# A change to a kernel

A Trainium2 kernel in raw Bass. Each change is traced through the code before it is run; then its result is given, and at the end why.

## The inputs

From the reference program:

~~~python
D_MODEL = 2048
BATCH = 1
SEQ = 256
DEPTH = 1
MEM_LEN = 256
EPS = 1e-6
NSA_HEADS = 8
NSA_KV_GROUPS = 2
NSA_HPG = NSA_HEADS // NSA_KV_GROUPS
HEAD_DIM = 128
CMP_BLOCK = 32
CMP_STRIDE = 16
CMP_HIDDEN = 256
SEL_BLOCK = 64
SEL_TOPK = 16
SEL_LOCAL = 2
FORCE_SCORE = 1e4
WINDOW = 512
WIN_QBLOCK = 128
SEL_QCHUNK = 32
RET_HEADS = 4
RET_QK_DIM = 128
RET_V_DIM = 256
RET_CHUNK = 128
MEM_HEADS = 4
MEM_HEAD_DIM = 256
REL_BUCKETS = 32
REL_MAX_DIST = 128
D_FF = 5632
CONV_WIDTH = 3
NSA_Q = NSA_HEADS * HEAD_DIM
NSA_KV = 3 * 2 * NSA_KV_GROUPS * HEAD_DIM
NSA_GATES = 3 * NSA_HEADS
RET_QK = RET_HEADS * RET_QK_DIM
RET_V = RET_HEADS * RET_V_DIM
MEM_Q = MEM_HEADS * MEM_HEAD_DIM
N_BRANCH = 3
BRANCH_GATES = N_BRANCH * D_MODEL
SPLITS = (NSA_Q, NSA_KV, NSA_GATES, RET_QK, RET_QK, RET_V, RET_V, MEM_Q, BRANCH_GATES)
IN_COLS = NSA_Q + NSA_KV + NSA_GATES + 2 * RET_QK + 2 * RET_V + MEM_Q + BRANCH_GATES
kernel_name = 'hybrid_nsa_retention_memory_block'
def setup_inputs(seed: int = 0) -> dict:
    key = jax.random.key(seed)
    ks = jax.random.split(key, 26)
    f32 = jnp.float32
    def nrm(k, shape, scale):
        return jax.random.normal(k, shape, f32) * scale
    def gain(k):
        return 1.0 + 0.05 * jax.random.normal(k, (DEPTH, D_MODEL), f32)
    flat_cmp = CMP_BLOCK * HEAD_DIM
    return {
        'x': nrm(ks[0], (BATCH, SEQ, D_MODEL), 1.0),
        'mem': nrm(ks[1], (BATCH, MEM_LEN, D_MODEL), 1.0),
        'w_in': nrm(ks[2], (DEPTH, D_MODEL, IN_COLS), D_MODEL ** -0.5),
        'cmp_pe_k': nrm(ks[3], (DEPTH, CMP_BLOCK, HEAD_DIM), 0.5),
        'cmp_w1_k': nrm(ks[4], (DEPTH, flat_cmp, CMP_HIDDEN), flat_cmp ** -0.5),
        'cmp_w2_k': nrm(ks[5], (DEPTH, CMP_HIDDEN, HEAD_DIM), CMP_HIDDEN ** -0.5),
        'cmp_pe_v': nrm(ks[6], (DEPTH, CMP_BLOCK, HEAD_DIM), 0.5),
        'cmp_w1_v': nrm(ks[7], (DEPTH, flat_cmp, CMP_HIDDEN), flat_cmp ** -0.5),
        'cmp_w2_v': nrm(ks[8], (DEPTH, CMP_HIDDEN, HEAD_DIM), CMP_HIDDEN ** -0.5),
        'rel_bias': nrm(ks[9], (REL_BUCKETS, NSA_HEADS), 0.5),
        'w_mem_kv': nrm(ks[10], (DEPTH, D_MODEL, 2 * MEM_Q), D_MODEL ** -0.5),
        'w_br_nsa': nrm(ks[11], (DEPTH, NSA_Q, D_MODEL), NSA_Q ** -0.5),
        'w_br_ret': nrm(ks[12], (DEPTH, RET_V, D_MODEL), RET_V ** -0.5),
        'w_br_mem': nrm(ks[13], (DEPTH, MEM_Q, D_MODEL), MEM_Q ** -0.5),
        'w_o': nrm(ks[14], (DEPTH, D_MODEL, D_MODEL), D_MODEL ** -0.5),
        'w_up': nrm(ks[15], (DEPTH, D_MODEL, 2 * D_FF), D_MODEL ** -0.5),
        'conv_w': nrm(ks[16], (DEPTH, CONV_WIDTH, 2 * D_FF), CONV_WIDTH ** -0.5),
        'conv_b': nrm(ks[17], (DEPTH, 2 * D_FF), 0.01),
        'w_down': nrm(ks[18], (DEPTH, D_FF, D_MODEL), D_FF ** -0.5),
        'g_pre_mix': gain(ks[19]),
        'g_post_mix': gain(ks[20]),
        'g_mem': gain(ks[21]),
        'g_pre_ffn': gain(ks[22]),
        'g_post_ffn': gain(ks[23]),
    }
def setup_inputs(seed=0):
    import zlib
    import numpy as np
    out = dict(_drawn_inputs(seed))
    spreads = {}
    factors = {'conv_b': 7.031,
     'g_mem': 5.878,
     'cmp_pe_k': 8.0,
     'cmp_w1_k': 5.173,
     'cmp_w2_k': 5.051,
     'rel_bias': 3.609}
    for name, (base, spread) in spreads.items():
        noise = np.random.default_rng([zlib.crc32(name.encode()), seed]).standard_normal(out[name].shape)
        drawn = base * np.exp(spread * noise) if base else spread * noise
        out[name] = __import__('jax').numpy.asarray(drawn.astype(out[name].dtype))
    for name, factor in factors.items():
        out[name] = (out[name] * factor).astype(out[name].dtype)
    return out
~~~

## The kernel

This version passes the check below. Parts that the changes do not touch are left out, as marked.

~~~python
import math
from contextlib import ExitStack
import numpy as np
import concourse.bass as bass
from concourse import mybir
F32 = mybir.dt.float32
F32R = mybir.dt.float32r
ACT = mybir.ActivationFunctionType
ALU = mybir.AluOpType
AX = mybir.AxisListType
P = 128
S = 256
D = 2048
KT = D // P
TT = S // P
# ... lines 16 to 18 left out
HEADS, GROUPS, DH = 8, 2, 128
# ... lines 20 to 23 left out
RH, RDK, RDV = 4, 128, 256
MH, MD = 4, 256
FF = 5632
# ... lines 27 to 29 left out
STEPS = FF // 512
# ... lines 31 to 43 left out
Q0, G0 = {}, {}
_q = _g = 0
for _n, _a, _b in PHASES:
    Q0[_n], G0[_n] = _q, _g
    _q, _g = _q + _a, _g + _b
QUADS = _q
A_X, A_M = 0, 4096
A_MQ, A_MK, A_MV = 0, 2048, 4096
A_NQ = 6144
A_KC, A_VC, A_KS, A_VS, A_KW, A_VW = (8192 + 512 * n for n in range(6))
A_RQ, A_RK, A_RV, A_RG = 0, 1024, 4096, 6144
A_MERGED, A_GATE = 0, 8192
NSA_P = [(768, NC0), (0, P), (P, P), (768 + NC0, NC), (2 * P, S), (2 * P + S, S)]
W_P, W_PT, W_CT, W_QS = 0, 792, 1560, 1816
W_MP, W_MPT, W_MS, W_MVS = 0, 512, 1024, 1536
W_QR, W_RT, W_IN, W_YB = 0, 512, 1024, 1408
W_RGT = 2048
# ... lines 61 to 67 stand in the diff
        self.eng, self.sem, self.n, self.base = eng, sem, 0, 0
    def add(self, ins):
        ins.then_inc(self.sem, 1)
        self.n += 1
    def wait(self):
        self.eng.wait_ge(self.sem, self.base + self.n)
# ... lines 74 to 76 left out
    def enter(self, i, per):
        self.start = self.n
        self.base, self.n = self.start + per * i, 0
    def leave(self, trips, per):
        assert self.n == per, (self.n, per)
        self.base, self.n = 0, self.start + trips * per
def build(nc, x, mem, w_in, cmp_pe_k, cmp_w1_k, cmp_w2_k, cmp_pe_v, cmp_w1_v, cmp_w2_v, rel_bias,
# ... lines 84 to 86 left out
    with ctx:
        def sb(name, shape, dt=F32):
            return ctx.enter_context(nc.sbuf_tensor(name, shape, dt))
        def sem(name):
            return ctx.enter_context(nc.semaphore(name))
        h_hi, h_lo = (sb(n, [P, KT, S], F32R) for n in ("h_hi", "h_lo"))
        m_hi, m_lo = (sb(n, [P, KT, S], F32R) for n in ("m_hi", "m_lo"))
        r_hi, r_lo = (sb(n, [P, 8 * S + P], F32R) for n in ("r_hi", "r_lo"))
        wraw = sb("wraw", [P, 4, CK, GW])
        whi, wlo = (sb(n, [P, 4, CK, GW], F32R) for n in ("whi", "wlo"))
        arena = sb("arena", [P, 12288])
        tables = sb("tables", [P, 2048])
        work = sb("work", [P, 2560])
        eye = sb("eye", [P, P])
# ... lines 101 to 113 left out
        ps = [ctx.enter_context(nc.psum_tensor(f"bank{i}", [P, 512], F32)) for i in range(8)]
        loaded = [sem(f"loaded{c}") for c in range(4)]
        hi_done, lo_done = sem("hi_done"), sem("lo_done")
        pe_done = sem("pe_done")
        evac = [sem(f"evac{b}") for b in range(2)]
        dch, ach, pch = sem("vector_chain"), sem("scalar_chain"), sem("pool_chain")
        s_x = [sem(f"x_in{n}") for n in range(2 * TT)]
# ... lines 121 to 123 left out
        s_ssq, s_var, s_rstd, s_xn = sem("ssq"), sem("var"), sem("rstd"), sem("xn")
        s_tr, s_trh, s_trl = sem("transposed"), sem("tile_hi"), sem("tile_lo")
        s_half = sem("half_const")
        s_vt, s_ve, s_neg, s_wide = sem("vectors_transposed"), sem("vectors_out"), sem("masked_row"), sem("bias_columns")
        s_rb, s_rbc, s_scr, s_tab, s_tab2 = sem("bias_row"), sem("bias_row_out"), sem("bias_stored"), sem("bias_in"), sem("ret_in")
# ... lines 129 to 140 stand in the diff
        s_sq, s_pad, s_gsc = sem("group_squares"), sem("pads"), sem("gain_used")
        s_gtt, s_hn, s_htt, s_hcp = sem("gates_transposed"), sem("hidden"), sem("hidden_transposed"), sem("hidden_copied")
        s_x2 = sem("x2")
        s_y, s_gelu, s_prod, s_ah, s_al = sem("conv_tap2"), sem("gelu"), sem("prod"), sem("act_hi"), sem("act_lo")
        s_f0, s_dn = sem("f_zero"), sem("down_out")
        s_fin, s_out = sem("final"), sem("out_stored")
        block = ctx.enter_context(nc.Block())
        X = arena[:, A_X:A_X + 4096].rearrange("p (t n) -> p t n", t=TT)
        M = arena[:, A_M:A_M + 4096].rearrange("p (t n) -> p t n", t=TT)
        GP = tables[:, :]
        half = st[:, 60:61]
        def bank(g, t=None):
            b = ps[g][:, :].rearrange("p (t n) -> p t n", t=TT)
            return b if t is None else b[:, t, :]
# ... lines 155 to 158 left out
        def up_group(s):
            return 2 * s + G0["up0"] // 2
# ... lines 161 to 165 left out
        def _(sp):
            def quad(q, src):
                for c in range(4):
                    if q:
                        sp.wait_ge(lo_done, 4 * (q - 1) + c + 1)
                    sp.dma_start(wraw[:, c], src(c)).then_inc(loaded[c], 16)
# ... lines 172 to 184 left out
            def quarters(dst, src, sems):
                for n in range(2 * TT):
                    sp.dma_start(piece(dst, n), src[0, (n % 2) * P:(n % 2 + 1) * P, 1024 * (n // 2):1024 * (n // 2 + 1)]).then_inc(sems[n], 16)
# ... lines 188 to 226 left out
            for n, (b, w) in enumerate(((2, w_br_mem), (0, w_br_nsa), (1, w_br_ret))):
                loop(Q0[f"bg{n}"], 4, 2, cols(w_in, C_BG + b * D))
                if n == 1:
                    sp.wait_ge(r_d, RH)
                    sp.dma_start(GP, g_post_mix.to_broadcast([P, D])).then_inc(s_gpost, 16)
                def pairs(i):
                    at = [sp.snap(4 * GW * i + GW * j) for j in range(4)]
                    return [lambda c, j=j: rows(w, 4 * (c % 2), at[2 * j + c // 2]) for j in range(2)]
# ... lines 235 to 243 stand in the diff
            def down(r0):
                w = w_down[0, bass.ds(r0, 512), :].rearrange("(k p) n -> p k n", p=P)
                return [lambda c, j=j: w[:, :, (4 * j + c) * GW:(4 * j + c + 1) * GW] for j in range(2)]
# ... lines 247 to 262 left out
        def _(pool):
# ... lines 264 to 270 left out
            def rstd(n):
                pool.wait_ge(s_var, n + 1)
                nc.gpsimd.tensor_tensor(st[:, 4:6], st[:, 2:4], half.to_broadcast([P, 2]), ALU.pow).then_inc(s_rstd, 1)
            rstd(0)
# ... lines 275 to 293 stand in the diff
            nc.gpsimd.memset(arena[:, A_M:A_M + 4096], 0.0).then_inc(s_f0, 1)
            rstd(4)
        @block.scalar
        def _(act):
            def hi(q, c):
                act.wait_ge(loaded[c], 16 * q + 16)
                if not (isinstance(q, int) and q == 0):
                    act.wait_ge(pe_done, 4 * q + (c - 3))
                nc.scalar.activation(whi[:, c], wraw[:, c], ACT.Copy).then_inc(hi_done, 1)
            def ahead(q, chunks=range(4)):
                for c in chunks:
                    hi(q + 1, c)
# ... lines 306 to 309 left out
            def squares(n, src, sems):
                if n >= 2:
                    act.wait_ge(s_var, n - 1)
                for k in range(2 * TT):
# ... lines 314 to 331 stand in the diff
            nc.scalar.activation(wgh[:, 0:24 * KT], wgr[:, :, :].rearrange("p k n -> p (k n)"), ACT.Copy).then_inc(s_wgh, 1)
# ... lines 333 to 365 left out
            for g, ph in enumerate(("rqk", "rv")):
                with act.Fori(0, 2) as i:
                    for j in range(2):
# ... lines 369 to 377 left out
                        nc.scalar.activation(work[0:NC, W_CT + P:W_CT + 2 * P], ps[5][0:NC, 384:512], ACT.Copy).then_inc(a_ta, 1)
                        ahead(q, NSA_AFTER)
                        act.wait_ge(a_o, h + 1)
# ... lines 381 to 389 stand in the diff
                    act.wait_ge(evac[b], G0[f"bg{n}"] // 2)
                if n == 0:
                    with act.Fori(0, 2) as i:
# ... lines 393 to 402 stand in the diff
                        ahead(2 * i + (q0 + k))
                        nc.scalar.activation(arena[:, bass.ds(1024 * i + (A_GATE + 512 * k), 512)], ps[j][:, :],
                                             ACT.Tanh, scale=0.5).then_inc(evac[j], 1)
                if n < 2:
                    plain(Q0[f"br{n}"], 2)
            with act.Fori(0, 2) as i:
                for j in range(2):
                    for b in range(2):
# ... lines 411 to 413 left out
                        nc.scalar.activation(m_hi[:, bass.ds(2 * k, 2), :].rearrange("p k s -> p (k s)"),
                                             arena[:, bass.ds(512 * k + A_MERGED, 512)], ACT.Copy, scale=0.5).then_inc(s_mgh, 1)
# ... lines 416 to 426 stand in the diff
                for n in range(4):
                    a, j = n // 2, n % 2
                    ahead(q + n)
                    if not (isinstance(s, int) and a == 0):
                        act.wait_ge(s_prod, 2 * s + a)
                    for t in range(2):
                        col = 4 * s + (44 * j + 2 * a + t)
                        e = nc.scalar.activation(work[:, W_Y + 512 * j + S * t:W_Y + 512 * j + S * (t + 1)], bank(j, t),
                                                 ACT.Identity, bias=conv[:, 3, bass.ds(col, 1)], scale=conv[:, 2, bass.ds(col, 1)])
                    e.then_inc(s_y, 1)
# ... lines 437 to 456 stand in the diff
                                             accum_out=sq[:, 0, t, g:g + 1])
                e.then_inc(s_sq, 1)
        @block.vector
        def _(dve):
# ... lines 461 to 464 left out
            dve.sem_inc(s_dn, 4)
            def lo(q, c):
                dve.wait_ge(hi_done, 4 * q + (c + 1))
                V.tensor_tensor(wlo[:, c], wraw[:, c], whi[:, c].bitcast(F32), ALU.subtract).then_inc(lo_done, 1)
# ... lines 469 to 494 stand in the diff
                                                   dst_hi[:, k + u, :].bitcast(F32), ALU.mult, ALU.subtract)
                    e.then_inc(s_trl, 1)
            dve.wait_ge(s_vt, 1)
# ... lines 498 to 508 stand in the diff
                            ALU.subtract).then_inc(s_wgl, 1)
            dve.wait_ge(s_oh, 32)
# ... lines 511 to 517 stand in the diff
            V.tensor_copy(peT[:, :, :].rearrange("p a n -> p (a n)"), ps[3][:, 0:64]).then_inc(s_ve, 1)
            for h in range(HEADS):
                dve.wait_ge(s_vt, 3 + h)
# ... lines 521 to 532 stand in the diff
                ch.enter(i, 2)
                for j in range(2):
# ... lines 535 to 543 left out
                    e.then_inc(m_p, 1)
# ... lines 545 to 558 stand in the diff
            dve.wait_ge(s_ve, 2)
            for n, src in enumerate((A_KC, A_VC)):
                base = arena[:, src:src + 512]
# ... lines 562 to 565 left out
                e.then_inc(s_bk, 1)
# ... lines 567 to 573 stand in the diff
                ahead(Q0["cmp"] + 2 * n + 1)
                b = (G0["cmp"] + n) % 2
                dve.wait_ge(s_ht, n + 1)
# ... lines 577 to 583 stand in the diff
                    V.tensor_copy(hid[:, :, :, :].rearrange("p a t n -> p (a t n)"), ps[7][:, 0:8 * CS]).then_inc(s_hcp, 1)
# ... lines 585 to 591 left out
            for g, (ph, base) in enumerate((("rqk", A_RQ), ("rv", A_RV))):
                with dve.Fori(0, 2) as i:
                    ch.enter(i, NSA_LINKS * 2)
                    for j in range(2):
# ... lines 596 to 606 left out
                        ch.add(V.tensor_reduce(st[:, 10:12], p1, AX.X, ALU.max))
# ... lines 608 to 614 stand in the diff
                        ch.link(V.tensor_tensor(st[:, 18:24].rearrange("p (t b) -> p t b", t=TT), st[:, 18:24].rearrange("p (t b) -> p t b", t=TT),
                                                sig[:, :, :].rearrange("p t (b h) -> p t b h", b=3)[:, :, :, bass.ds(h, 1)].squeeze(), ALU.mult))
                        for n, (o, w) in enumerate(NSA_P):
# ... lines 618 to 652 stand in the diff
                    V.tensor_tensor(work[:, W_IN:W_IN + S], ps[3][:, 0:S], tables[:, bass.ds(S * r + 1024, S)], ALU.mult)
                    V.tensor_tensor(work[:, W_IN + S:W_IN + S + P], ps[3][:, S:S + P], tables[:, bass.ds(S * r + 1024, P)],
                                    ALU.mult).then_inc(r_d, 1)
# ... lines 656 to 677 left out
            for n in range(3):
                q0 = Q0[f"bg{n}"] + (4 if n == 0 else 0)
                with dve.Fori(0, 2 if n == 0 else 4) as i:
                    for j in range(2):
                        ahead(2 * i + (q0 + j))
# ... lines 683 to 718 stand in the diff
            dve.sem_inc(s_gsc, 1)
            def post(dst, k, done):
                V.scalar_tensor_tensor(piece(dst, k), piece(M, k), st[:, 4 + k % 2:5 + k % 2], piece(X, k), ALU.mult, ALU.add).then_inc(done, 1)
# ... lines 722 to 727 left out
            def up_quads(q, s):
                for n in range(4):
                    a, j = n // 2, n % 2
                    ahead(q + n)
                    dve.wait_ge(s_y, 4 * s + (n + 1))
                    for tap in (1, 0):
                        for t in range(2):
                            d = 2 - tap
                            y = work[:, W_Y + 512 * j + S * t + d:W_Y + 512 * j + S * (t + 1)]
                            e = V.scalar_tensor_tensor(y, bank(j, t)[:, 0:S - d], conv[:, tap, bass.ds(4 * s + (44 * j + 2 * a + t), 1)], y,
                                                       ALU.mult, ALU.add)
                            if tap:
                                ch.add(e)
                        if tap:
                            ch.wait()
                    e.then_inc(evac[j], 1)
                    if j:
                        dve.wait_ge(s_gelu, 2 * s + (a + 1))
                        dve.wait_ge(evac[1], up_group(s) + a + 1)
                        if not isinstance(s, int):
# ... lines 748 to 774 stand in the diff
                f = M[:, :, GW * g:GW * (g + 1)]
                ch.add(V.tensor_tensor(f, f, GP[:, GW * g:GW * (g + 1)].unsqueeze(1).to_broadcast([P, TT, GW]), ALU.mult))
            for g in range(8):
                if g < 4:
                    ahead(Q0["dn"], (g,))
# ... lines 780 to 787 stand in the diff
        def _(pe):
            T = nc.tensor
            def chunk_t(q, c, b, hi_, lo_, k0, first, last, n=S):
# ... lines 791 to 800 left out
            def chunk_n(q, c, b, hi_, lo_, k0, first, last):
                pe.wait_ge(lo_done, 4 * q + (c + 1))
                for k in range(CK):
                    for t in range(TT):
                        xh, xl = hi_(k0 + k)[:, t * P:(t + 1) * P], lo_(k0 + k)[:, t * P:(t + 1) * P]
                        wh, wl = whi[:, c, k, :], wlo[:, c, k, :]
                        o = bank(b, t)
                        T.matmul(o, xh, wh, start=first and k == 0 and t == 0, stop=False, skip_group_check=True)
                        T.matmul(o, xh, wl, start=False, stop=False, skip_group_check=True)
                        e = T.matmul(o, xl, wh, start=False, stop=last and k == CK - 1, skip_group_check=True)
                e.then_inc(pe_done, 1)
# ... lines 812 to 822 left out
            def quad(chunk, q, b, before, x_, between={}, tiles_ready=None):
                if -1 in between:
                    between[-1]()
# ... lines 826 to 832 stand in the diff
            def quads(chunk, ph, trips, x_, k=0):
# ... lines 834 to 848 stand in the diff
            pe.wait_ge(s_rows, 48)
# ... lines 850 to 857 stand in the diff
                T.transpose(ps[2][:, 88 * k:88 * (k + 1)], work[0:88, P * (1 + k):P * (2 + k)], eye[0:88, 0:88])
# ... lines 859 to 875 left out
            for t in range(TT):
# ... lines 877 to 886 stand in the diff
            with pe.Fori(0, 2) as i:
# ... lines 888 to 894 stand in the diff
                        for t in range(TT):
# ... lines 896 to 899 left out
                    def transposes():
                        pe.wait_ge(m_p, m + 1)
                        for u in range(TT):
                            for t in range(TT):
                                e = T.transpose(bank(4, u)[:, t * P:(t + 1) * P], work[:, W_MP + S * t + P * u:W_MP + S * t + P * (u + 1)], eye[:, :])
# ... lines 905 to 910 stand in the diff
                                e = T.matmul(bank(6, d), work[:, W_MVS + S * u + P * d:W_MVS + S * u + P * (d + 1)],
                                             work[:, W_MPT + S * u:W_MPT + S * (u + 1)], start=u == 0, stop=u == 1)
                        e.then_inc(m_o, 1)
# ... lines 914 to 1023 left out
            for n, y in enumerate((YM, YA, YR)):
# ... lines 1025 to 1030 left out
                with pe.Fori(0, 2) as i:
                    for j in range(2):
                        for c in range(4):
# ... lines 1034 to 1057 stand in the diff
    for d in range(P // 2):
        rot[d + P // 2, d] = -1.0
# ... lines 1060 to 1073 left out
    scale = RDK ** -0.5
    parts = [cos, cos * scale, sin, sin * scale]
# ... lines 1076 to 1094 left out
~~~

## The check

Each version is built for the chip and then run in the instruction-level simulator with its race detector on. The run must end, and the outputs must be finite and agree with the reference within bounds. A version can fail by a data race, a semaphore race, a deadlock, NaN or inf, wrong values, a read of memory that it has not written, or a refusal by the build. The simulator fills memory that was never written with NaN and refuses most reads of bytes that still belong to an earlier tile. The race detector takes semaphore waits and drains, with what follows from them, as order. Queue order serves between TensorE's matmuls and transposes, except in the row-tile case below; on another engine it does not order a compute instruction's write after an earlier compute instruction's read, whatever the distance. It also counts as data races, when nothing orders them, two engines on one PSUM bank and 32-partition quadrant, reads included; two matmuls from different row tiles of one tiling mode into one bank and quadrant; and two Pool instructions in which different Q7 cores both read or both write the same 16 partitions, the cores being counted from each operand's start partition. A wait on an engine's compute instruction covers its earlier compute instructions. Most reads of SBUF or PSUM bytes last written under another tensor's name are refused, padding included.

## Change 1, to the kernel above

~~~diff
--- before.py
+++ after.py
@@ -61,7 +61,7 @@
 W_RB = 1408
 W_SIG, W_HID = 0, 0
 W_Y, W_PROD, W_TMP = 0, 1024, 0
-NSA_LINKS, RET_LINKS = 11, 8
+NSA_LINKS, RET_LINKS = 11, 7
 NSA_BEFORE, NSA_AFTER = (0, 1, 2), (3,)
 class Chain:
     def __init__(self, eng, sem):
@@ -129,12 +129,12 @@
         s_wgh, s_wgl, s_gp, s_gt, s_sig = sem("wg_hi"), sem("wg_lo"), sem("gate_ps"), sem("gate_tanh"), sem("gate_sig")
         s_bk, s_bkh, s_bkl = sem("blocks"), sem("blocks_hi"), sem("blocks_lo")
         s_ht, s_hid, s_kc, s_kce = sem("hid_tanh"), sem("hid"), sem("kc_ps"), sem("kc_out")
-        m_st, m_s, m_nm, m_ex, m_p, m_t, m_te, m_o, m_h, m_l = (sem("mem_" + n) for n in (
-            "staged", "scores", "max", "exp", "probs", "transposed", "pt", "out", "hi", "lo"))
+        m_qst, m_vst, m_s, m_nm, m_ex, m_p, m_t, m_te, m_o, m_h, m_l = (sem("mem_" + n) for n in (
+            "queries_staged", "values_staged", "scores", "max", "exp", "probs", "transposed", "pt", "out", "hi", "lo"))
         a_st, a_s, a_nm, a_ex, a_p, a_t, a_ta, a_tv, a_o, a_h, a_l = (sem("nsa_" + n) for n in (
             "staged", "scores", "max", "exp", "probs", "transposed", "pt_win", "pt_sel", "out", "hi", "lo"))
-        r_r, r_q, r_i, r_d, r_o, r_v, r_rs, r_y, r_t, r_h, r_l = (sem("ret_" + n) for n in (
-            "rotated", "qk", "inner", "decayed", "out", "var", "rstd", "y", "transposed", "hi", "lo"))
+        r_c, r_r, r_q, r_i, r_d, r_o, r_v, r_rs, r_y, r_t, r_h, r_l = (sem("ret_" + n) for n in (
+            "cosines", "rotated", "qk", "inner", "decayed", "out", "var", "rstd", "y", "transposed", "hi", "lo"))
         s_rgt, s_stats = sem("rg_tanh"), sem("stats_made")
         s_mg, s_mgh, s_mgl = sem("merged"), sem("merged_hi"), sem("merged_lo")
         s_gpost = sem("gpost_in")
@@ -235,9 +235,8 @@
                 loop(Q0[f"br{n}"], 2, 2, pairs)
             for n in range(2):
                 quad(Q0["wo"] + n, lambda c: rows(w_o, 4 * c, GW * n))
-                if n == 0:
-                    sp.wait_ge(s_mgl, KT // 2)
-                    quarters(X, x, s_x)
+            sp.wait_ge(s_mgl, KT // 2)
+            quarters(X, x, s_x)
             loop(Q0["wo"] + 2, 3, 2, cols(w_o, 2 * GW))
             def up_col(n):
                 return (n // 2) * GW + (n % 2) * FF
@@ -275,19 +274,43 @@
             rstd(1)
             pool.wait_ge(s_scr, 16)
             for b in range(2):
+                pool.wait_ge(evac[b], G0["mk"] // 2)
+            nc.gpsimd.tensor_copy(work[:, W_MS:W_MS + 512], arena[:, A_MQ:A_MQ + 512]).then_inc(m_qst, 1)
+            for b in range(2):
                 pool.wait_ge(evac[b], G0["nq"] // 2)
-            with pool.Fori(0, MH) as m:
+            def values(m):
+                pool.wait_ge(m_qst, m + 1)
                 pool.wait_ge(m_o, m + 1)
-                nc.gpsimd.tensor_copy(work[:, W_MS:W_MS + 512], arena[:, bass.ds(512 * m + A_MQ, 512)]).then_inc(m_st, 1)
-                pool.wait_ge(m_st, 2 * m + 1)
-                nc.gpsimd.tensor_copy(work[:, W_MVS:W_MVS + 512], arena[:, bass.ds(512 * m + A_MV, 512)]).then_inc(m_st, 1)
+                nc.gpsimd.tensor_copy(work[:, W_MVS:W_MVS + 512], arena[:, bass.ds(512 * m + A_MV, 512)]).then_inc(m_vst, 1)
+            with pool.Fori(0, MH - 1) as m:
+                values(m)
+                pool.wait_ge(m_s, m + 1)
+                pool.wait_ge(m_vst, m + 1)
+                nc.gpsimd.tensor_copy(work[:, W_MS:W_MS + 512], arena[:, bass.ds(512 * m + (A_MQ + 512), 512)]).then_inc(m_qst, 1)
+            values(MH - 1)
             pool.wait_ge(s_bkl, 2)
             with pool.Fori(0, HEADS) as h:
                 pool.wait_ge(a_s, h + 1)
                 nc.gpsimd.tensor_copy(work[:, W_QS:W_QS + S], arena[:, bass.ds(S * h + A_NQ, S)]).then_inc(a_st, 1)
-            with pool.Fori(0, RH) as r:
+            pool.wait_ge(s_tab2, 16)
+            pool.wait_ge(a_o, HEADS)
+            for b in range(2):
+                pool.wait_ge(evac[b], G0["rv"] // 2)
+            qk = arena[:, A_RQ:A_RQ + 2048].rearrange("p (a n) -> p a n", a=2)
+            def cosines(r):
+                nc.gpsimd.tensor_tensor(work[:, W_QR:W_QR + 512].rearrange("p (a n) -> p a n", a=2), qk[:, :, bass.ds(S * r, S)],
+                                        tables[:, 0:512].rearrange("p (a n) -> p a n", a=2), ALU.mult).then_inc(r_c, 1)
+            def head_rstd(r):
                 pool.wait_ge(r_v, r + 1)
                 nc.gpsimd.tensor_tensor(st[:, 44:46], st[:, 42:44], half.to_broadcast([P, 2]), ALU.pow).then_inc(r_rs, 1)
+            cosines(0)
+            with pool.Fori(0, RH - 1) as r:
+                pool.wait_ge(r_c, r + 1)
+                pool.wait_ge(r_i, r + 1)
+                cosines(r + 1)
+                pool.wait_ge(r_c, r + 2)
+                head_rstd(r)
+            head_rstd(RH - 1)
             rstd(2)
             rstd(3)
             pool.wait_ge(s_trl, 3 * KT // 2)
@@ -314,18 +337,20 @@
                     act.wait_ge(*sems(k))
                     nc.scalar.activation((r_hi, r_lo)[k % 2][:, 1024 * (k // 2):1024 * (k // 2 + 1)], piece(src, k), ACT.Square,
                                          accum_out=sq[:, n % 2, k % 2, k // 2:k // 2 + 1]).then_inc(s_ssq, 1)
-            def tiles_hi(dst, n):
-                for k in range(0, KT, 2):
+            def tiles_hi(dst, n, pairs=range(0, KT, 2)):
+                for k in pairs:
                     act.wait_ge(s_tr, (KT * n + k) // 2 + 1)
                     for u in range(2):
                         e = nc.scalar.activation(dst[:, k + u, :], bank(2 + (k // 2) % 6, u), ACT.Copy,
                                                  scale=gain[:, n * KT + k + u:n * KT + k + u + 1])
                     e.then_inc(s_trh, 1)
             squares(0, X, lambda k: (s_x[k], 16))
+            hi(0, 0)
+            act.wait_ge(s_ve, 1)
             for c in range(4):
-                hi(0, c)
-            act.wait_ge(s_ve, 1)
-            tiles_hi(h_hi, 0)
+                if c < 3:
+                    hi(0, c + 1)
+                tiles_hi(h_hi, 0, range(4 * c, 4 * c + 4, 2))
             ahead(0)
             act.wait_ge(s_wg, 16)
             act.wait_ge(s_pad, 4)
@@ -381,9 +406,12 @@
                         nc.scalar.activation(m_hi[:, bass.ds(h + 8, 1), :], ps[6][:, 0:S].unsqueeze(1), ACT.Copy).then_inc(a_h, 1)
             with act.Fori(0, 2) as i:
                 for j in range(2):
-                    ahead(2 * i + (Q0["rg"] + j))
+                    q = 2 * i + (Q0["rg"] + j)
+                    ahead(q, (0, 1, 2))
+                    act.wait_ge(pe_done, 4 * q + 4)
                     act.wait_ge(evac[1 - j], i + (G0["rg"] // 2 + j))
                     nc.scalar.activation(work[:, W_RGT:W_RGT + 512], ps[j][:, :], ACT.Tanh, scale=0.5).then_inc(s_rgt, 1)
+                    ahead(q, (3,))
             for n in range(3):
                 q0 = Q0[f"bg{n}"]
                 for b in range(2):
@@ -393,10 +421,10 @@
                         for j in range(2):
                             r, q = 2 * i + j, 2 * i + (q0 + j)
                             ahead(q)
+                            act.wait_ge(r_t, r + 1)
+                            nc.scalar.activation(r_hi[:, bass.ds(512 * r, 512)], ps[6][:, :], ACT.Copy).then_inc(r_h, 1)
                             nc.scalar.activation(arena[:, bass.ds(1024 * i + (A_GATE + 512 * j), 512)], ps[j][:, :],
                                                  ACT.Tanh, scale=0.5).then_inc(evac[j], 1)
-                            act.wait_ge(r_t, r + 1)
-                            nc.scalar.activation(r_hi[:, bass.ds(512 * r, 512)], ps[6][:, :], ACT.Copy).then_inc(r_h, 1)
                 with act.Fori(0, 2 if n == 0 else 4) as i:
                     for j in range(2):
                         k = 8 - (4 if n == 0 else 8) + j
@@ -416,11 +444,14 @@
             act.wait_ge(s_var, 1)
             with act.Fori(0, 4) as i:
                 for j in range(2):
-                    ahead(2 * i + (Q0["wo"] + j))
+                    q = 2 * i + (Q0["wo"] + j)
+                    ahead(q, (0, 1, 2))
+                    act.wait_ge(pe_done, 4 * q + 4)
                     for t in range(TT):
                         e = nc.scalar.activation(work[:, 512 * j + S * t:512 * j + S * (t + 1)], bank(j, t), ACT.Square,
                                                  accum_out=sq[:, 0, t, bass.ds(2 * i + j, 1)])
                     e.then_inc(s_sq, 1)
+                    ahead(q, (3,))
             squares(3, X, lambda k: (s_x2, k + 1))
             tiles_hi(h_hi, 2)
             def up_quads(q, s):
@@ -437,20 +468,22 @@
                     if j:
                         act.wait_ge(evac[0], up_group(s) + a + 1)
                         nc.scalar.activation(work[:, W_Y:W_Y + 512], work[:, W_Y:W_Y + 512], ACT.Gelu_apprx_tanh).then_inc(s_gelu, 1)
-            def split_hi(s):
+            def split_hi(s, u):
                 act.wait_ge(s_prod, 2 * s + 2)
-                nc.scalar.activation(r_hi[:, 0:1024], work[:, W_PROD:W_PROD + 1024], ACT.Copy).then_inc(s_ah, 1)
+                nc.scalar.activation(r_hi[:, 1024 * u:1024 * (u + 1)], work[:, W_PROD:W_PROD + 1024], ACT.Copy).then_inc(s_ah, 1)
             up_quads(Q0["up0"], 0)
-            split_hi(0)
-            with act.Fori(0, STEPS - 1) as i:
-                q = 6 * i + Q0["ffn"]
-                up_quads(q, i + 1)
-                ahead(q + 4)
-                ahead(q + 5)
-                split_hi(i + 1)
+            split_hi(0, 0)
+            with act.Fori(0, (STEPS - 1) // 2) as i:
+                for u in range(2):
+                    q = 12 * i + (Q0["ffn"] + 6 * u)
+                    up_quads(q, 2 * i + (u + 1))
+                    ahead(q + 4)
+                    split_hi(2 * i + (u + 1), 1 - u)
+                    ahead(q + 5)
+            ahead(Q0["dn"], (0,))
             for g in range(8):
-                if g < 4:
-                    ahead(Q0["dn"], (g,))
+                if g < 3:
+                    ahead(Q0["dn"], (g + 1,))
                 act.wait_ge(s_dn, 4 + 8 * (STEPS - 1) + g + 1)
                 for t in range(TT):
                     e = nc.scalar.activation(h_hi[:, 2 * g + t, :], M[:, t, GW * g:GW * (g + 1)], ACT.Square,
@@ -469,26 +502,30 @@
             def ahead(q, chunks=range(4)):
                 for c in chunks:
                     lo(q + 1, c)
-            def store(q, b, dst, scale=None):
+            def store(q, b, dst, scale=None, chunks=(0, 1, 2)):
+                ahead(q, chunks)
                 dve.wait_ge(pe_done, 4 * q + 4)
                 if scale is None:
-                    return V.tensor_copy(dst, ps[b][:, :]).then_inc(evac[b], 1)
-                return V.tensor_scalar(dst, ps[b][:, :], scale, None, ALU.mult).then_inc(evac[b], 1)
+                    V.tensor_copy(dst, ps[b][:, :]).then_inc(evac[b], 1)
+                else:
+                    V.tensor_scalar(dst, ps[b][:, :], scale, None, ALU.mult).then_inc(evac[b], 1)
+                ahead(q, (3,))
             def stores(q0, trips, base, scale=None):
                 with dve.Fori(0, trips) as i:
                     for j in range(2):
-                        ahead(2 * i + (q0 + j))
                         store(2 * i + (q0 + j), j, arena[:, bass.ds(1024 * i + (base + 512 * j), 512)], scale)
-            def mean_square(n, parts, ready):
+            def mean_square(n, parts, ready, meanwhile=None):
                 dve.wait_ge(*ready)
                 ch.link(V.tensor_reduce(st[:, 0:2], sq[:, n % 2, :, 0:parts], AX.X, ALU.add))
                 V.tensor_scalar(st[:, 2:4], st[:, 0:2], 1.0 / D, EPS, ALU.mult, ALU.add).then_inc(s_var, 1)
+                if meanwhile:
+                    meanwhile()
                 dve.wait_ge(s_rstd, n + 1)
             def normed(dst, src):
                 for k in range(2 * TT):
                     V.tensor_scalar(piece(dst, k), piece(src, k), st[:, 4 + k % 2:5 + k % 2], None, ALU.mult).then_inc(s_xn, 1)
-            def tiles_lo(dst_hi, dst, n):
-                for k in range(0, KT, 2):
+            def tiles_lo(dst_hi, dst, n, pairs=range(0, KT, 2)):
+                for k in pairs:
                     dve.wait_ge(s_trh, (KT * n + k) // 2 + 1)
                     for u in range(2):
                         e = V.scalar_tensor_tensor(dst[:, k + u, :], bank(2 + (k // 2) % 6, u), gain[:, n * KT + k + u:n * KT + k + u + 1],
@@ -498,11 +535,10 @@
             V.tensor_copy(gain[:, :], ps[2][:, 0:48]).then_inc(s_ve, 1)
             mean_square(0, 2, (s_ssq, 4))
             normed(X, X)
+            dve.wait_ge(s_ve, 1)
             for c in range(4):
                 lo(0, c)
-            dve.wait_ge(s_ve, 1)
-            tiles_lo(h_hi, h_lo, 0)
-            ahead(0)
+                tiles_lo(h_hi, h_lo, 0, range(4 * c, 4 * c + 4, 2))
             store(0, 0, arena[:, A_MQ:A_MQ + 512], 1.0 / math.sqrt(MD))
             dve.wait_ge(s_wgh, 1)
             V.tensor_tensor(wgl[:, 0:24 * KT], wgr[:, :, :].rearrange("p k n -> p (k n)"), wgh[:, 0:24 * KT].bitcast(F32),
@@ -511,7 +547,6 @@
             dve.wait_ge(s_neg, 1)
             V.tensor_copy(work[0:BUCKETS + 1, 1536:2560].rearrange("p (h n) -> p h n", h=HEADS),
                           work[0:BUCKETS + 1, W_RB:W_RB + HEADS].unsqueeze(2).to_broadcast([BUCKETS + 1, HEADS, P])).then_inc(s_wide, 1)
-            ahead(1)
             store(1, 1, arena[:, A_MQ + 512:A_MQ + 1024], 1.0 / math.sqrt(MD))
             dve.wait_ge(s_vt, 2)
             V.tensor_copy(conv[:, :, :].rearrange("p a n -> p (a n)"), ps[2][:, 0:352])
@@ -521,12 +556,10 @@
                 V.tensor_copy(arena[:, A_GATE + REL * h:A_GATE + REL * (h + 1)], ps[4 + h % 3][:, 0:REL]).then_inc(s_rbc, 1)
             mean_square(1, 2, (s_ssq, 8))
             normed(M, M)
-            ahead(2)
-            store(2, 0, arena[:, A_MQ + 1024:A_MQ + 1536], 1.0 / math.sqrt(MD))
             dve.wait_ge(s_gtt, 1)
             V.tensor_scalar(sig[:, :, :], ps[7][:, 256:304].rearrange("p (t n) -> p t n", t=TT), 0.5, 0.5, ALU.mult, ALU.add).then_inc(s_sig, 1)
+            store(2, 0, arena[:, A_MQ + 1024:A_MQ + 1536], 1.0 / math.sqrt(MD))
             tiles_lo(m_hi, m_lo, 1)
-            ahead(3)
             store(3, 1, arena[:, A_MQ + 1536:A_MQ + 2048], 1.0 / math.sqrt(MD))
             stores(Q0["mk"], 4, A_MK)
             with dve.Fori(0, 2) as i:
@@ -545,14 +578,12 @@
                     ahead(q, (1, 2))
                     dve.wait_ge(m_t, m + 1)
                     V.tensor_copy(work[:, W_MPT:W_MPT + 512], ps[4][:, :]).then_inc(m_te, 1)
-                    ahead(q, (3,))
-                    store(q, j, arena[:, bass.ds(1024 * i + (A_NQ + 512 * j), 512)], DH ** -0.5)
+                    store(q, j, arena[:, bass.ds(1024 * i + (A_NQ + 512 * j), 512)], DH ** -0.5, ())
                     dve.wait_ge(m_h, m + 1)
                     V.tensor_tensor(m_lo[:, bass.ds(2 * m, 2), :], bank(6), m_hi[:, bass.ds(2 * m, 2), :].bitcast(F32),
                                     ALU.subtract).then_inc(m_l, 1)
                 ch.leave(2, 2)
             for n, dst in enumerate((A_KC, A_VC)):
-                ahead(Q0["kv0"] + n)
                 store(Q0["kv0"] + n, n, arena[:, dst:dst + 512])
             dve.wait_ge(evac[0], G0["kv0"] // 2 + 1)
             dve.wait_ge(evac[1], G0["kv0"] // 2 + 1)
@@ -567,7 +598,6 @@
             for n in range(2):
                 dve.wait_ge(s_bkh, n + 1)
                 V.tensor_tensor(blocks(r_lo, n), wblocks(n), blocks(r_hi, n).bitcast(F32), ALU.subtract).then_inc(s_bkl, 1)
-            ahead(Q0["kv0"] + 2)
             store(Q0["kv0"] + 2, 0, arena[:, A_KS:A_KS + 512])
             for n in range(2):
                 ahead(Q0["cmp"] + 2 * n)
@@ -577,7 +607,6 @@
                 hn = work[0:2 * CS, W_HID + S * n:W_HID + S * (n + 1)]
                 V.scalar_tensor_tensor(hn, hn, 1.0, ps[b][0:2 * CS, 0:S], ALU.add, ALU.mult).then_inc(evac[b], 1)
             for n, dst in enumerate((A_VS, A_KW, A_VW)):
-                ahead(Q0["kv1"] + n)
                 store(Q0["kv1"] + n, (G0["kv1"] + n) % 2, arena[:, dst:dst + 512])
                 if n == 0:
                     dve.wait_ge(s_htt, 1)
@@ -608,7 +637,6 @@
                         ch.add(V.tensor_reduce(st[:, 6:7], c0, AX.X, ALU.max))
                         ch.link(V.tensor_reduce(st[:, 9:10], c1, AX.X, ALU.max))
                         V.tensor_scalar(st[:, 0:6], st[:, 6:12], MASKED / 10, -1.0, ALU.max, ALU.mult).then_inc(a_nm, 1)
-                        ahead(q, NSA_BEFORE[:1])
                         dve.wait_ge(a_ex, h + 1)
                         ch.link(V.tensor_scalar(st[:, 12:18], st[:, 12:18], 1e-30, None, ALU.max))
                         ch.link(V.reciprocal(st[:, 18:24], st[:, 12:18]))
@@ -618,35 +646,34 @@
                             e = V.tensor_scalar(work[:, W_P + o:W_P + o + w], work[:, W_P + o:W_P + o + w],
                                                 st[:, 18 + n:19 + n], None, ALU.mult)
                         e.then_inc(a_p, 1)
-                        ahead(q, NSA_BEFORE[1:])
+                        ahead(q, NSA_BEFORE)
                         dve.wait_ge(a_t, h + 1)
                         V.tensor_copy(work[:, W_PT:W_PT + 384], ps[4][:, 0:384])
                         V.tensor_copy(work[0:NC0, W_CT:W_CT + P], ps[4][0:NC0, 384:512]).then_inc(a_tv, 1)
-                        ahead(q, NSA_AFTER)
-                        store(q, j, arena[:, bass.ds(1024 * i + (base + 512 * j), 512)])
+                        store(q, j, arena[:, bass.ds(1024 * i + (base + 512 * j), 512)], chunks=())
                         dve.wait_ge(a_h, h + 1)
                         V.tensor_tensor(m_lo[:, bass.ds(h + 8, 1), :], ps[6][:, 0:S].unsqueeze(1), m_hi[:, bass.ds(h + 8, 1), :].bitcast(F32),
                                         ALU.subtract).then_inc(a_l, 1)
                     ch.leave(2, NSA_LINKS * 2)
             with dve.Fori(0, 2) as i:
                 for j in range(2):
-                    ahead(2 * i + (Q0["rg"] + j))
+                    q = 2 * i + (Q0["rg"] + j)
+                    ahead(q, (0, 1, 2))
                     dve.wait_ge(s_rgt, 2 * i + (j + 1))
                     V.scalar_tensor_tensor(arena[:, bass.ds(1024 * i + (A_RG + 512 * j), 512)], work[:, W_RGT:W_RGT + 512], 1.0,
                                            ps[j][:, :], ALU.add, ALU.mult).then_inc(evac[j], 1)
+                    ahead(q, (3,))
             dve.wait_ge(s_tab2, 16)
             for b in range(2):
                 dve.wait_ge(evac[b], G0["bg0"] // 2)
-            qk = arena[:, A_RQ:A_RQ + 2048].rearrange("p (a n) -> p a n", a=2)
             with dve.Fori(0, 2) as i:
                 ch.enter(i, RET_LINKS * 2)
                 for j in range(2):
                     r, q = 2 * i + j, 2 * i + (Q0["bg0"] + j)
                     qr = work[:, W_QR:W_QR + 512]
-                    ch.add(V.tensor_tensor(qr.rearrange("p (a n) -> p a n", a=2), qk[:, :, bass.ds(S * r, S)],
-                                           tables[:, 0:512].rearrange("p (a n) -> p a n", a=2), ALU.mult))
                     dve.wait_ge(r_r, r + 1)
                     ch.link(V.tensor_tensor(work[:, W_RT:W_RT + 512], ps[2][:, :], tables[:, 512:1024], ALU.mult))
+                    dve.wait_ge(r_c, r + 1)
                     V.tensor_tensor(qr, qr, work[:, W_RT:W_RT + 512], ALU.add).then_inc(r_q, 1)
                     ahead(q, (0,))
                     dve.wait_ge(r_i, r + 1)
@@ -683,36 +710,41 @@
                 for b in range(2):
                     dve.wait_ge(evac[b], G0[f"br{n}"] // 2)
                 with dve.Fori(0, 2) as i:
-                    ch.enter(i, 4 if n else 0)
+                    ch.enter(i, (0, 8, 4)[n])
                     for j in range(2):
                         for b in range(2):
                             q, k = 2 * i + (Q0[f"br{n}"] + j), 4 * i + (2 * j + b)
-                            ahead(q, (2 * b, 2 * b + 1))
                             gate, sum_ = arena[:, bass.ds(512 * k + A_GATE, 512)], arena[:, bass.ds(512 * k + A_MERGED, 512)]
-                            dve.wait_ge(pe_done, 4 * q + (2 * b + 2))
                             if n == 0:
+                                ahead(q, (2 * b, 2 * b + 1))
+                                dve.wait_ge(pe_done, 4 * q + (2 * b + 2))
                                 V.scalar_tensor_tensor(sum_, gate, 1.0, ps[b][:, :], ALU.add, ALU.mult).then_inc(evac[b], 1)
                                 continue
                             tmp = work[:, W_TMP + 512 * b:W_TMP + 512 * (b + 1)]
+                            dve.wait_ge(pe_done, 4 * q + (2 * b + 2))
                             ch.link(V.scalar_tensor_tensor(tmp, gate, 1.0, ps[b][:, :], ALU.add, ALU.mult))
+                            dve.sem_inc(evac[b], 1)
                             e = V.tensor_tensor(sum_, sum_, tmp, ALU.add)
                             if n == 1:
-                                e.then_inc(evac[b], 1)
+                                ch.add(e)
+                                ahead(q, (2 * b, 2 * b + 1))
                                 continue
-                            dve.sem_inc(evac[b], 1)
                             e.then_inc(s_mg, 1)
+                            ahead(q, (2 * b, 2 * b + 1))
                             dve.wait_ge(s_mgh, k + 1)
                             V.scalar_tensor_tensor(m_lo[:, bass.ds(2 * k, 2), :].rearrange("p k s -> p (k s)"), sum_, 0.5,
                                                    m_hi[:, bass.ds(2 * k, 2), :].rearrange("p k s -> p (k s)").bitcast(F32),
                                                    ALU.mult, ALU.subtract).then_inc(s_mgl, 1)
-                    ch.leave(2, 4 if n else 0)
+                    ch.leave(2, (0, 8, 4)[n])
             dve.wait_ge(s_gpost, 16)
             with dve.Fori(0, 4) as i:
                 for j in range(2):
-                    ahead(2 * i + (Q0["wo"] + j))
+                    q = 2 * i + (Q0["wo"] + j)
+                    ahead(q, (0, 1, 2))
                     dve.wait_ge(s_sq, 2 * i + (j + 1))
                     V.tensor_tensor(M[:, :, bass.ds(512 * i + GW * j, GW)], bank(j),
                                     GP[:, bass.ds(512 * i + GW * j, GW)].unsqueeze(1).to_broadcast([P, TT, GW]), ALU.mult).then_inc(evac[j], 1)
+                    ahead(q, (3,))
             mean_square(2, 8, (s_sq, 8))
             dve.wait_ge(evac[0], G0["up0"] // 2)
             dve.wait_ge(evac[1], G0["up0"] // 2)
@@ -748,27 +780,28 @@
                             dve.wait_ge(s_ah, s)
                         V.tensor_tensor(work[:, W_PROD + 512 * a:W_PROD + 512 * (a + 1)], work[:, W_Y:W_Y + 512],
                                         work[:, W_Y + 512:W_Y + 1024], ALU.mult).then_inc(s_prod, 1)
-            def split_lo(s):
+            def split_lo(s, u):
                 dve.wait_ge(s_ah, s + 1)
-                V.tensor_tensor(r_lo[:, 0:1024], work[:, W_PROD:W_PROD + 1024], r_hi[:, 0:1024].bitcast(F32), ALU.subtract).then_inc(s_al, 1)
+                V.tensor_tensor(r_lo[:, 1024 * u:1024 * (u + 1)], work[:, W_PROD:W_PROD + 1024],
+                                r_hi[:, 1024 * u:1024 * (u + 1)].bitcast(F32), ALU.subtract).then_inc(s_al, 1)
             def down_group(q, g):
                 dve.wait_ge(pe_done, 4 * q + (g + 1))
                 f = M[:, :, GW * g:GW * (g + 1)]
                 return V.tensor_tensor(f, bank(2 + g % 4), f, ALU.add)
-            def down(q):
-                for g in range(8):
-                    ahead(q + g // 4, (g % 4,))
-                    down_group(q, g).then_inc(s_dn, 1)
             up_quads(Q0["up0"], 0)
-            split_lo(0)
+            split_lo(0, 0)
             dve.wait_ge(s_f0, 1)
-            with dve.Fori(0, STEPS - 1) as i:
-                ch.enter(i, 8)
-                q = 6 * i + Q0["ffn"]
-                up_quads(q, i + 1)
-                down(q + 4)
-                split_lo(i + 1)
-                ch.leave(STEPS - 1, 8)
+            with dve.Fori(0, (STEPS - 1) // 2) as i:
+                ch.enter(i, 16)
+                for u in range(2):
+                    q = 12 * i + (Q0["ffn"] + 6 * u)
+                    up_quads(q, 2 * i + (u + 1))
+                    for g in range(8):
+                        ahead(q + 4 + g // 4, (g % 4,))
+                        down_group(q + 4, g).then_inc(s_dn, 1)
+                        if g == 3:
+                            split_lo(2 * i + (u + 1), 1 - u)
+                ch.leave((STEPS - 1) // 2, 16)
             dve.wait_ge(s_gpost, 32)
             def times_gain(g):
                 dve.wait_ge(s_sq, 8 + g + 1)
@@ -780,8 +813,8 @@
                 down_group(Q0["dn"], g).then_inc(s_dn, 1)
                 if g:
                     times_gain(g - 1)
-            times_gain(7)
-            mean_square(4, 8, (s_sq, 16))
+            mean_square(4, 8, (s_sq, 16), lambda: times_gain(7))
+            ch.wait()
             for k in range(2 * TT):
                 post(M, k, s_fin)
         @block.tensor
@@ -826,7 +859,7 @@
                 bank_free(b, before)
                 for c in range(4):
                     if tiles_ready is not None:
-                        pe.wait_ge(s_trl, tiles_ready + 2 * c + 2)
+                        pe.wait_ge(tiles_ready[0], tiles_ready[1] + 2 * c + 2)
                     chunk(q, c, b, *x_, 4 * c, c == 0, c == 3)
                     if c in between:
                         between[c]()
@@ -834,15 +867,17 @@
                 with pe.Fori(0, trips) as i:
                     for j in range(2):
                         quad(chunk, 2 * i + (Q0[ph] + k + j), j, i + (G0[ph] + k) // 2, x_)
-            def transpose_tiles(src, n, before):
-                for k in range(0, KT, 2):
-                    if k % 8 == 0:
-                        pe.wait_ge(s_xn, before + 2 * (k // 8) + 2)
-                    if k >= 12:
-                        pe.wait_ge(s_trl, (KT * n + k) // 2 - 5)
+            def transpose_tiles(src, n, before, pairs):
+                for k in pairs:
+                    if k % 4 == 0:
+                        pe.wait_ge(s_xn, before + 2 * (k // 4) + 2)
+                    if k == 5 and n == 1:
+                        pe.wait_ge(s_sig, 1)
+                    if k >= 6:
+                        pe.wait_ge(s_trl, KT * n // 2 + k - 5)
                     for u in range(2):
                         for t in range(TT):
-                            e = T.transpose(bank(2 + (k // 2) % 6, u)[:, t * P:(t + 1) * P], src[:, t, (k + u) * P:(k + u + 1) * P], eye[:, :])
+                            e = T.transpose(bank(2 + k % 6, u)[:, t * P:(t + 1) * P], src[:, t, (2 * k + u) * P:(2 * k + u + 1) * P], eye[:, :])
                     e.then_inc(s_tr, 1)
             for free in (m_o, a_s):
                 pe.sem_inc(free, 1)
@@ -850,8 +885,8 @@
             pe.wait_ge(s_eye, 16)
             T.transpose(ps[2][:, 0:48], work[0:48, 0:P], eye[0:48, 0:48]).then_inc(s_vt, 1)
             pe.wait_ge(s_ve, 1)
-            transpose_tiles(X, 0, 0)
-            quad(chunk_t, 0, 0, 0, H, tiles_ready=0)
+            transpose_tiles(X, 0, 0, range(6))
+            quad(chunk_t, 0, 0, 0, H, {0: lambda: transpose_tiles(X, 0, 0, (6, 7))}, tiles_ready=(s_trl, 0))
             quad(chunk_t, 1, 1, 0, H)
             pe.wait_ge(s_rows2, 96)
             for k in range(4):
@@ -877,10 +912,9 @@
                 e = T.transpose(ps[7][:, 256 + 24 * t:256 + 24 * (t + 1)], work[0:24, W_SIG + P * t:W_SIG + P * (t + 1)], eye[0:24, 0:24])
             e.then_inc(s_gtt, 1)
             quad(chunk_t, 2, 0, 1, H)
-            pe.wait_ge(s_sig, 1)
             pe.wait_ge(s_rbc, HEADS)
-            transpose_tiles(M, 1, 4)
-            quad(chunk_t, 3, 1, 1, H)
+            transpose_tiles(M, 1, 4, range(6))
+            quad(chunk_t, 3, 1, 1, H, {0: lambda: transpose_tiles(M, 1, 4, (6, 7))})
             pe.wait_ge(s_trl, KT)
             quads(chunk_t, "mk", 2, MM)
             quads(chunk_n, "mv", 2, MM)
@@ -888,7 +922,7 @@
                 for j in range(2):
                     m, q = 2 * i + j, 2 * i + (Q0["nq"] + j)
                     def scores():
-                        pe.wait_ge(m_st, 2 * m + 2)
+                        pe.wait_ge(m_qst, m + 1)
                         if j == 0:
                             for b in range(2):
                                 pe.wait_ge(evac[b], G0["nq"] // 2)
@@ -905,6 +939,7 @@
                         e.then_inc(m_t, 1)
                     def output():
                         pe.wait_ge(m_te, m + 1)
+                        pe.wait_ge(m_vst, m + 1)
                         pe.wait_ge(m_l, m + 1)
                         for d in range(2):
                             for u in range(TT):
@@ -1034,24 +1069,28 @@
                             if c % 2 == 0:
                                 bank_free(c // 2, 2 * i + (G0[f"br{n}"] // 2 + j))
                             chunk_t(2 * i + (Q0[f"br{n}"] + j), c, c // 2, *y, 4 * (c % 2), c % 2 == 0, c % 2 == 1)
-            pe.wait_ge(s_mgl, KT // 2)
-            quads(chunk_n, "wo", 4, MM)
-            transpose_tiles(M, 2, 8)
+            quad(chunk_n, Q0["wo"], 0, G0["wo"] // 2, MM, tiles_ready=(s_mgl, 0))
+            quad(chunk_n, Q0["wo"] + 1, 1, G0["wo"] // 2, MM)
+            quads(chunk_n, "wo", 3, MM, 2)
             def up_quads(q, s):
                 for n in range(4):
-                    quad(chunk_t, q + n, n % 2, up_group(s) + n // 2, H,
-                         tiles_ready=KT if isinstance(s, int) and n == 0 else None)
-            def down(q, s):
+                    if isinstance(s, int) and n == 0:
+                        transpose_tiles(M, 2, 8, range(6))
+                        quad(chunk_t, q, 0, up_group(s), H, {0: lambda: transpose_tiles(M, 2, 8, (6, 7))}, tiles_ready=(s_trl, KT))
+                        continue
+                    quad(chunk_t, q + n, n % 2, up_group(s) + n // 2, H)
+            def down(q, s, u):
                 pe.wait_ge(s_al, s + 1)
                 for g in range(8):
                     pe.wait_ge(s_dn, 8 * s + g + 1)
-                    chunk_n(q + g // 4, g % 4, 2 + g % 4, *YR, 0, True, True)
+                    chunk_n(q + g // 4, g % 4, 2 + g % 4, *YR, 4 * u, True, True)
             up_quads(Q0["up0"], 0)
-            with pe.Fori(0, STEPS - 1) as i:
-                q = 6 * i + Q0["ffn"]
-                up_quads(q, i + 1)
-                down(q + 4, i)
-            down(Q0["dn"], STEPS - 1)
+            with pe.Fori(0, (STEPS - 1) // 2) as i:
+                for u in range(2):
+                    q = 12 * i + (Q0["ffn"] + 6 * u)
+                    up_quads(q, 2 * i + (u + 1))
+                    down(q + 4, 2 * i + u, u)
+            down(Q0["dn"], STEPS - 1, 0)
 def constants():
     eye = np.eye(P, dtype=np.float32)
     rot = np.zeros((P, P), np.float32)
~~~

### Trace

1. Hunks in order.
 - `RET_LINKS` 8→7; `m_st` splits into `m_qst`/`m_vst`; new `r_c`.
 - SP: x reload moves behind quad wo+1.
 - Pool: query/value staging separated; `cosines` moved from DVE to Pool.
 - ACT: `hi(0,c)` interleaved with `tiles_hi`; rg and wo loops split `ahead`; bg0 order swapped; `split_hi` alternates r halves; dn `ahead` one chunk sooner.
 - DVE: `store` contains `ahead`; `meanwhile`; sig before store(2); br loops reorder and use 8 links for n=1; `split_lo` after g=3.
 - PE: `transpose_tiles` takes pair indices, pairs 6 and 7 inside a quad; wo waits per chunk; down reads tile 4u.

2. Transposes. Pair k uses bank 2+k%6, as 2+(k//2)%6 did. `s_xn` waits: k=0 gives before+2, k=4 gives before+4, as before. Pair 6 waits `s_trl` 8n+1, pair 7 waits 8n+2, so banks 2 and 3 are released by pairs 0 and 1. Chunk c waits 2c+2, which is pairs up to 2c+1. Pair 5 of n=1 takes bank 7 and waits `s_sig`. Same numbers throughout.

3. Can pairs 6 and 7 inside quad 0 deadlock? Chunk 0 needs `hi(0,0)`, `lo(0,0)` and trl 2. ACT issues hi(0,0), hi(0,1), pairs 0-1; DVE issues lo(0,0), pairs 0-1. Later lo(0,c) needs hi(0,c), issued one round earlier. Quad 3 needs hi(3,0) before ACT reaches pair 6 of M. ACT's order there is left out, but the old DVE did `ahead(2)` before `tiles_lo`, so an ACT that ran those tiles first would already have stopped. No cycle.

4. Does store(0) overwrite X under pair 6? It writes arena 0:512 after `pe_done` 4; the transposes precede chunk 1 on PE, whose matmuls complete in order. Closed.

5. `store`: lo(q+1,0..2), wait pe_done 4q+4, copy, lo(q+1,3). Of PE, hi(q+1,3) needs only pe_done 4q+4. In nq and NSA `chunks=()` leaves chunk 3 alone, and chunks 0-2 stay explicit. Each chunk is made once, so `lo_done` keeps its count.

6. Memory staging. First query copy waits `evac[b]` ≥ G0["mk"]//2 and s_scr 16; store(3) follows the `W_RB` reader and all bias copies on DVE, so 1024:1536 is free. Trips: m=0, values(0) needs m_qst 1 and m_o 1 (pre-incremented); then m_s 1, m_vst 1, queries 1 gives m_qst 2. Trip m=2 gives m_qst 4; values(3) waits m_qst 4, m_o 4. PE scores wait m_qst m+1, output waits m_vst m+1. The increment of `m_s` is on a left-out line; its role as the score count per head is consistent with its name. V is protected by evac nq before values(0). Nothing is unordered.

7. Cosines. The write to `W_QR` 0:512 overlaps `W_P`; a_o 8 follows every PE read of probabilities. `evac` ≥ G0["rv"]//2 covers the four rqk stores in arena 0:2048. s_tab2 covers tables. Trip r: wait r_c r+1 and r_i r+1, then cosines(r+1), r_c r+2, then rstd. DVE adds only after r_c r+1, and r_i r+1 follows the PE reads that waited r_q. Last: cosines(3), r_c 4; head_rstd(3) after the loop. SP overwrites tables after r_d 4, which follows r_c 4. fp32 multiply in SBUF on Pool is legal. One `ch.add` vanished, so 7 agrees.

8. bg0 swap. ACT now waits r_t r+1 before releasing bank j, needed only by quad q+2. The old ACT likewise waited r_t r+1 before making hi(q+2), so PE must already issue it earlier; a callback at -1 also precedes `bank_free`. Closed.

9. rg: ACT j=1 waits evac[0], incremented by DVE before its chunk 3. Explicit pe_done 4q+4 replaces what hi chunk 3 gave. wo: ACT squares then s_sq, DVE reads the same bank after s_sq; no bank conflict.

10. br loops. n=1: link plus add, over 2×2 accesses, is 8; n=2 is 4. `sem_inc(evac)` comes after the link wait, so the bank and gate read are complete. Is tmp or sum_ unordered now? Tmp 0 is read by the add of k; the link of k+1 waits past that add before k+2 writes it. Across n=1→2 the same link covers k=6, and n=2's first link covers k=7. Closed.

11. wo on PE: chunk c needs tiles 4c..4c+3, from s_mgl 2c+1 and 2c+2. Quads wo, wo+1, then three trips with (G0+2)//2+i: eight in all. X reload still waits s_mgl 8.

12. FFN. STEPS=11, so 5 trips of 2. Step s goes to half s%2: split(0,0); i=0,u=0 writes s=1 in half 1 while PE reads s=0 in half 0; i=2,u=1 writes s=6 in half 0 and reads 5 in half 1; i=4,u=1 writes s=10 in half 0; final down(10,0) reads tiles 0..3. Is half s%2 free? `ahead(q+4)` reaches pe_done 4(q+5), inside down(s-1), so down(s-2) is over, and that followed split_lo(s-2). Links: 8 per step, 16 per trip.

13. `split_lo` after g=3 waits s_ah, set after hi(q+5,3), needing of PE only group 3. PE group 4 waits dn of group 0. DVE's lo(q+6,0) comes after split_lo and ACT's `ahead(q+5)`. No cycle. The later `W_PROD` write sits behind DVE's `ch.wait` in up_quads, which covers the split_lo read. M accumulation across steps is ordered through s_dn and pe_done.

14. Tail: ACT makes hi(dn+1,0), then 1,2,3 at g=0,1,2, each on PE completions that do not need ACT's squares. `times_gain(7)` waits s_sq 16, and `ch.wait()` stands before `post`, so M is complete.

15. Forecast: the riskiest new access is Pool's `cosines(r + 1)` into `W_QR`, closed by `pool.wait_ge(r_i, r + 1)`; next is the alternating r half, closed by hi's pe_done wait. No fault followed from a printed line; the remaining risk lies in left-out PE and ACT lines. A pass is expected.

Verdict before the run: it passes the check (chance of passing: 85 in 100).

### Result

The version passed the check.

## Why change 1 passed

A near version failed with a data race:

~~~text
RaceCondition: Single-core race (core 0)
READ(arena) without proper synchronization with prior op WRITE(arena) which is DVE instruction #1330, but this READ is only synchronized with DVE instructions through #1329.
Prior Instruction I-6053 : DVE TensorTensor wait:S[group_squares]>=16 out=[dt.float32@arena_set+5888:[[12288, 128], [2048, 2], [1, 256]]] in=[dt.float32@arena_set+5888:[[12288, 128], [2048, 2], [1, 256]], dt.float32@tables_set+1792:[[2048, 128], [0, 2], [1, 256]]] op=AluOpType.mult  update:S[vector_chain]++1
[cut]
~~~

From that version to this one:

~~~diff
--- before.py
+++ after.py
@@ -815,4 +815,5 @@
                     times_gain(g - 1)
             mean_square(4, 8, (s_sq, 16), lambda: times_gain(7))
+            ch.wait()
             for k in range(2 * TT):
                 post(M, k, s_fin)
~~~

The place closest to breaking is the tail of the vector block. `mean_square(4, 8, (s_sq, 16), lambda: times_gain(7))` now issues the last gain product after the `ch.link(...)` of the reduce, so that link no longer covers it. `s_var` is incremented before `meanwhile()`, so the wait on `s_rstd` does not cover it either. Its `ch.add` is covered only by the new `ch.wait()` before `post(M, k, s_fin)`.

The near version differs by exactly that line. Its message names the write: out `arena_set+5888`, which is 4096 + 1792, M's columns 1792 to 2047, that is `times_gain(7)`, with gain input at `tables_set+1792` and `vector_chain` incremented. The reader is cut off; it is likely `post` with k = 2, the first piece that reaches those columns. The pair is DVE against DVE, "only synchronized with DVE instructions through #1329".

The deciding rule comes from the message and the statement of the check: VectorE's queue order does not order this read after the write. The Trainium skill's "VectorE: DVE Perf Modes" agrees that a same-engine read-after-write needs a semaphore, but also measured that one intervening DVE op removes the stale read. Two posts likely stand between here, so harm on a chip is not shown (not run).

In the old order `times_gain(7)` came before `mean_square`, whose link covered it.

The trace in hindsight. The forecast was right. Step 14 decided it: "`ch.wait()` stands before `post`, so M is complete". It omits why `s_rstd` is not enough: `s_var` precedes the product. Step 15 ranked `cosines(r + 1)` as riskiest; the near run concerns step 14's line instead.

Recounted: `s_trl` 8n+1 and 8n+2, `m_qst` up to 4, chain 8 and 4 in the branch loops, 16 per FFN trip, 8 wo quads, `s_sq` 16.

Steps 3, 6, 7 and 8 rested partly on left-out ACT or PE lines (who increments `m_s` and `r_i`, and ACT's order around the M tiles). The pass settles those doubts for the simulator only.

To carry over. When a VectorE instruction is moved past the chain link that used to cover it, check whether the next reader of its output has a semaphore wait counting that instruction; a handshake whose increment was issued before it does not.
